# A change to a kernel

A Trainium2 kernel in raw Bass. Each change is traced through the code before it is run; then its result is given, and at the end why.

## The inputs

From the reference program:

~~~python
D_MODEL = 1024
BATCH = 1
SEQ = 1024
DEPTH = 1
CHUNK = 64
D_MIX = D_MODEL
D_CONV = D_MIX // 2
CONV_GROUPS = 8
CONV_WIDTH = 31
HEAD_DIM = 64
N_HEADS = (D_MIX - D_CONV) // HEAD_DIM
N_KV = 2
GROUP = N_HEADS // N_KV
WINDOW = 128
WINDOW_CHUNKS = WINDOW // CHUNK
IN_COLS = 2 * D_CONV + N_HEADS * HEAD_DIM + 2 * N_KV * HEAD_DIM
N_EXPERTS = 32
TOP_K = 4
D_FF = D_MODEL
SWIGLU_LIMIT = 7.0
SWIGLU_ALPHA = 1.702
EXPERT_BLOCK = 128
EPS = 1e-5
kernel_name = "hybrid_conformer_swa_sink_moe_block"
_drawn_inputs = setup_inputs
def setup_inputs(seed: int = 0) -> dict:
    key = jax.random.key(seed)
    ks = jax.random.split(key, 20)
    f32 = jnp.float32
    nrm = lambda k, shape, s: jax.random.normal(k, shape, f32) * s
    return {
        "x": nrm(ks[0], (BATCH, SEQ, D_MODEL), 1.0),
        "norm1_g": 1.0 + nrm(ks[1], (D_MODEL,), 0.02),
        "w_in": nrm(ks[2], (D_MODEL, IN_COLS), D_MODEL ** -0.5),
        "conv_w": nrm(ks[3], (CONV_WIDTH, D_CONV), CONV_WIDTH ** -0.5),
        "conv_b": nrm(ks[4], (D_CONV,), 0.02),
        "conv_ln_g": 1.0 + nrm(ks[5], (D_CONV,), 0.02),
        "conv_ln_b": nrm(ks[6], (D_CONV,), 0.02),
        "q_norm_g": 1.0 + nrm(ks[7], (HEAD_DIM,), 0.02),
        "k_norm_g": 1.0 + nrm(ks[8], (HEAD_DIM,), 0.02),
        "sinks": nrm(ks[9], (N_HEADS,), 1.0),
        "w_out": nrm(ks[10], (D_MIX, D_MODEL), D_MIX ** -0.5),
        "norm2_g": 1.0 + nrm(ks[11], (D_MODEL,), 0.02),
        "router_w": nrm(ks[12], (D_MODEL, N_EXPERTS), D_MODEL ** -0.5),
        "router_b": nrm(ks[13], (N_EXPERTS,), 0.01),
        "w1": nrm(ks[14], (N_EXPERTS, D_MODEL, 2 * D_FF), D_MODEL ** -0.5),
        "b1": nrm(ks[15], (N_EXPERTS, 2 * D_FF), 0.02),
        "w2": nrm(ks[16], (N_EXPERTS, D_FF, D_MODEL), D_FF ** -0.5),
        "b2": nrm(ks[17], (N_EXPERTS, D_MODEL), 0.02),
    }
def setup_inputs(seed=0):
    import zlib
    import numpy as np
    out = dict(_drawn_inputs(seed))
    spreads = {}
    factors = {'q_norm_g': 6.055, 'k_norm_g': 3.577, 'sinks': 4.121, 'b1': 5.498, 'b2': 6.289}
    for name, (base, spread) in spreads.items():
        noise = np.random.default_rng([zlib.crc32(name.encode()), seed]).standard_normal(out[name].shape)
        drawn = base * np.exp(spread * noise) if base else spread * noise
        out[name] = __import__('jax').numpy.asarray(drawn.astype(out[name].dtype))
    for name, factor in factors.items():
        out[name] = (out[name] * factor).astype(out[name].dtype)
    return out
~~~

## The kernel

This version passes the check below. Parts that the changes do not touch are left out, as marked.

~~~python
from contextlib import ExitStack
import numpy as np
import concourse.bass as bass
from concourse import mybir
P = 128
SEQ, D = 1024, 1024
NT = SEQ // P
KD = D // P
D_CONV, WIDTH = 512, 31
CT = D_CONV // P
PAD = WIDTH - 1
HD, NH, NKV = 64, 8, 2
# ... lines 13 to 16 left out
NE, TOPK, FF = 32, 4, 1024
MT = FF // P
SLOTS = 256
WIDTHS = [128, 136, 144, 152, 176, 192, 256]
TQ = 64
QMAX = NE + SEQ * TOPK // SLOTS
# ... lines 23 to 26 left out
def hybrid_block(nc, x, norm1_g, w_in, conv_w, conv_b, conv_ln_g, conv_ln_b, q_norm_g, k_norm_g, sinks,
                 w_out, norm2_g, router_w, router_b, w1, b1, w2, b2, out):
    f32, bf16, i32, u32 = mybir.dt.float32, mybir.dt.bfloat16, mybir.dt.int32, mybir.dt.uint32
    ALU, ACT, AX = mybir.AluOpType, mybir.ActivationFunctionType, mybir.AxisListType
# ... lines 31 to 34 left out
    with ExitStack() as ctx:
        ctx.enter_context(nc.allow_non_contiguous_dma(reason="small constants"))
        def sb(name, shape, dt=f32):
            return ctx.enter_context(nc.sbuf_tensor(name, shape, dt))
# ... lines 39 to 53 left out
        xT = part(96, KD, SLOTS)
        act = part(104, MT, SLOTS)
        yT = part(112, KD, SLOTS)
        g1 = part(120, 2, SLOTS)
        sg = part(122, 2, SLOTS)
        l1 = part(124, 2, SLOTS)
        tt = part(126, 2, SLOTS)
# ... lines 61 to 68 left out
        S = part(9.5, NH, WIN)
        prob = part(15.5, NH, SLOTS)
# ... lines 71 to 95 left out
        ident = sb("ident", [P, P])
        ones_f = sb("ones_f", [P, P])
# ... lines 98 to 100 left out
        iota_s = sb("iota_s", [P, SLOTS], bf16)
        iota_e = sb("iota_e", [P, NE])
        tokcode = sb("tokcode", [P, NT, 2], bf16)
        tokid = sb("tokid", [P, NT])
        qcol = sb("qcol", [P, 1])
        cols = sb("cols", [P, 32 + CT * WIDTH])
        b1T = sb("b1T", [P, NE * 2 * MT])
        rw = sb("rw", [P, KD, NE])
        sink = sb("sink", [P, NH])
        rb = sb("rb", [P, NE])
        mhalf = sb("mhalf", [P, 16])
        ss = sb("ss", [P, 3, 16])
        rs = sb("rs", [P, 3, 16])
        mx = sb("mx", [P, NH])
        nmx = sb("nmx", [P, NH])
        sd = sb("sd", [P, NH])
        es = sb("es", [P, NH])
        den = sb("den", [P, NH])
        rden = sb("rden", [P, NH])
        lg = sb("lg", [P, NE])
        lgT = sb("lgT", [P, P])
        fold = sb("fold", [P, NE])
        top8 = sb("top8", [P, 8])
        ix8 = sb("ix8", [P, 8], u32)
        ixf = sb("ixf", [P, 8])
        mk = sb("mk", [P, 2, NE])
        eg = sb("eg", [P, NE])
        gg = sb("gg", [P, NE])
        gs = sb("gs", [P, 4])
        Mb = sb("Mb", [P, NT, NE], bf16)
        Mf = sb("Mf", [P, NT, NE])
        pos = sb("pos", [P, NT, NE])
        nE = sb("nE", [P, NE])
# ... lines 134 to 146 stand in the diff
        idf = sb("idf", [P, 4])
        idx_next = sb("idx_next", [P, 2], i32)
        first_rows = sb("first_rows", [2, 2], i32)
        idx_cur = sb("idx_cur", [P, 2], i32)
        gate_cur = sb("gate_cur", [P, 2])
        lnv = sb("lnv", [P, 2, NT // 2])
        lnr = sb("lnr", [P, 2, NT // 2])
        b1c = sb("b1c", [P, 2 * MT])
        G1, G2, CB, LG, LB, QG, KG, CW = 0, 8, 16, 20, 24, 28, 29, 32
        def col(c):
            return cols[:, c:c + 1]
        bank = [ctx.enter_context(nc.psum_tensor(f"bank{b}", [P, HALF], f32)) for b in range(8)]
        x_in = [sem(f"x_in{t}") for t in range(NT)]
        wcv_in, wqkv_in, wo_in = [sem(f"wcv_in{i}") for i in range(2)], sem("wqkv_in"), sem("wo_in")
        first_tap, gate_mm, val_mm, rden_ready, s_clear = (
            sem(n) for n in ("first_tap", "gate_mm", "val_mm", "rden_ready", "s_clear"))
        rows_in, small_in = sem("rows_in"), sem("small_in")
        xh_in = [sem(f"xh_in{i}") for i in range(2)]
        b2_in, ident_ready, consts = sem("b2_in"), sem("ident_ready"), sem("consts")
        cols_mm, cols_done, b1_mm, b1_done = sem("cols_mm"), sem("cols_done"), sem("b1_mm"), sem("b1_done")
        xsq, xss, xrs, u_ready = sem("xsq"), sem("xss"), sem("xrs"), sem("u_ready")
        ut_mm, ut_act, ut_dve = sem("ut_mm"), sem("ut_act"), sem("ut_dve")
        glu_mm, glu_ev, z_ready = sem("glu_mm"), sem("glu_ev"), sem("z_ready")
        q_mm, kv_mm, q_ev, kv_ev = sem("q_mm"), sem("kv_mm"), sem("q_ev"), sem("kv_ev")
        hss, hrs, qn_ready = sem("hss"), sem("hrs"), sem("qn_ready")
        qt_mm, qt_ev, s_mm, s_ev = sem("qt_mm"), sem("qt_ev"), sem("s_mm"), sem("s_ev")
        m_ready, e_ready, p_ready = sem("m_ready"), sem("e_ready"), sem("p_ready")
        pt_mm, pt_ev, o_mm, o_ev = sem("pt_mm"), sem("pt_ev"), sem("o_mm"), sem("o_ev")
        conv_done, mean_mm, cen_done, csq_done, var_mm = (sem(n) for n in (
            "conv_done", "mean_mm", "cen_done", "csq_done", "var_mm"))
        lvar, lrs, ln_mm, cn_done, mix_ready = (sem(n) for n in ("lvar", "lrs", "ln_mm", "cn_done", "mix_ready"))
        wo_mm, h_half, h_ready, h_sq, h_rs, v_ready = (sem(n) for n in (
            "wo_mm", "h_half", "h_ready", "h_sq", "h_rs", "v_ready"))
        vt_mm, vt_ev, lg_mm, lg_neg, eg_ready, gate_ready, mask_ready, lt_mm, lt_ev, fold_ready = (
            sem(n) for n in ("vt_mm", "vt_ev", "lg_mm", "lg_neg", "eg_ready", "gate_ready", "mask_ready", "lt_mm", "lt_ev",
                             "fold_ready"))
# ... lines 183 to 185 left out
        rank_mm, diag_ready, tab_mm, tab_ready = (sem(n) for n in ("rank_mm", "diag_ready", "tab_mm", "tab_ready"))
# ... lines 187 to 196 left out
        dve_own, act_own, pool_own, dve_loop = sem("dve_own"), sem("act_own"), sem("pool_own"), sem("dve_loop")
# ... lines 198 to 222 left out
        def load_b2(sp, e):
            src = b2[e:e + 1, :] if isinstance(e, int) else b2[ds(e, 1), :]
            sp.dma_start(b2_rows, src.to_broadcast([P, D])).then_inc(b2_in, 16)
        @block.sync
        def _(sp):
# ... lines 228 to 240 left out
            for i, (lo, n) in enumerate(((0, P), (P, D_CONV - P))):
# ... lines 242 to 275 left out
            sp.wait_ge(tab_ready, 1)
            n_pass = sp.value_load(tabI[0:1, 3 * TQ:3 * TQ + 1], min_val=NE, max_val=QMAX)
            with sp.Fori(1, n_pass) as q:
                e = sp.value_load(tabI[0:1, ds(q, 1)], min_val=0, max_val=NE - 1)
# ... lines 280 to 298 left out
                                        in_offset=bass.IndirectOffsetOnAxis(ap=idx_next[:, h:h + 1], axis=0)
                                        ).then_inc(gath_in[h], 16)
        def add_rows(pool, h, rows):
            n = rows.shape[0]
            pool.indirect_dma_start(out=out2, out_offset=bass.IndirectOffsetOnAxis(ap=idx_cur[0:n, h:h + 1], axis=0),
                                    in_=rows, in_offset=None, compute_op=ALU.add).then_inc(added[h], 16)
        @block.gpsimd
        def _(pool):
            own = [0]
            def link(ins):
                own[0] += 1
                ins.then_inc(pool_own, 1)
                pool.wait_ge(pool_own, own[0])
            def rsqrt_mean(dst, src, n, done):
                w = src.shape[-1]
                link(pool.tensor_scalar(src, src, 1.0 / n, EPS, ALU.mult, ALU.add))
                pool.tensor_tensor(dst, src, mhalf[:, 0:w], ALU.pow).then_inc(done, 1)
            link(pool.memset(ident[:], 0.0))
            link(pool.affine_select(out=ident[:], in_=ident[:], compare_op=ALU.not_equal, fill=1.0, base=0,
                                    pattern=[[-1, P]], channel_multiplier=1))
            pool.sem_inc(ident_ready, 1)
            link(pool.memset(mhalf[:, 0:16], -0.5))
            link(pool.memset(zT[:, :, 0:PAD], 0.0))
            for t in range(NT):
                pool.wait_ge(xss, t + 1)
                rsqrt_mean(rs[:, 0, t:t + 1], ss[:, 0, t:t + 1], D, xrs)
            link(pool.memset(ones_f[:], 1.0))
            link(pool.memset(ones_ln[:], 1.0 / D_CONV))
            link(pool.memset(ones_b[:], 1.0))
            link(pool.affine_select(out=tri_b[:], in_=ones_b[:], compare_op=ALU.is_gt, fill=0.0, base=0,
                                    pattern=[[1, P]], channel_multiplier=-1))
            link(pool.memset(kT[:, 0:CHUNK], 0.0))
            link(pool.memset(prob, 0.0))
# ... lines 332 to 342 stand in the diff
                pool.wait_ge(glu_ev, 2 * (i + 1))
                c, h = divmod(i, 2)
                pool.tensor_tensor(zT[:, c, PAD + h * HALF:PAD + (h + 1) * HALF], sigb[:, i % 2, :],
                                   valb[:, i % 2, :], ALU.mult).then_inc(z_ready, 1)
            def qk_rsqrt(s):
                pool.wait_ge(hss, s + 1)
                if s >= 1:
                    pool.wait_ge(qn_ready, s)
                rsqrt_mean(rs[:, 1, 0:10], ss[:, 1, 0:10], HD, hrs)
            pool.wait_ge(b1_mm, 1)
            pool.memset(S, NEG).then_inc(s_clear, 1)
            for i in range(EARLY):
                glu(i)
            qk_rsqrt(0)
            for s in ATTN:
                if s + 1 < NT:
                    qk_rsqrt(s + 1)
                if unit_of(s) is not None:
                    glu(unit_of(s))
            for h in range(2):
                pool.wait_ge(lvar, h + 1)
                pool.tensor_tensor(lnr[:, h, :], lnv[:, h, :], mhalf[:, 0:NT // 2], ALU.pow).then_inc(lrs, 1)
            for t in range(NT):
                pool.wait_ge(h_sq, t + 1)
                rsqrt_mean(rs[:, 2, t:t + 1], ss[:, 2, t:t + 1], D, h_rs)
            for i in range(2):
                pool.wait_ge(row_out[i], 16 * (NT // 2))
            gather(pool, 1)
            for i in range(4):
                pool.wait_ge(h_out[i], 16 * (NT // 4))
            link(pool.memset(zeros, 0.0))
            for i in range(2):
                pool.indirect_dma_start(out=out2, out_offset=bass.IndirectOffsetOnAxis(ap=first_rows[:, i:i + 1], axis=0),
                                        in_=zeros, in_offset=None, compute_op=ALU.add).then_inc(added[i], 16)
            pool.wait_ge(tab_ready, 1)
            n_pass = pool.value_load(tabI[0:1, 3 * TQ:3 * TQ + 1], min_val=NE, max_val=QMAX)
            with pool.Fori(0, n_pass) as q:
                over = pool.value_load(tabI[0:1, ds(q + TQ, 1)])
# ... lines 381 to 394 left out
        def act_pass(a, q, over):
# ... lines 396 to 401 left out
            def take_yT(d):
                a.wait_ge(y_mm, q8 + d + 1)
                a.activation(yT[:, d, :], bank[2 + d % 2][:, 0:SLOTS], ACT.Copy).then_inc(yT_ev, 1)
# ... lines 405 to 435 left out
        def _(a):
            own = [0]
            def link(ins):
                own[0] += 1
                ins.then_inc(act_own, 1)
                a.wait_ge(act_own, own[0])
            def rows(v, n):
                return v.rearrange("(r c) -> r c", r=n)
            small = [(rows_b1, b1.rearrange("e (m c) -> (e m) c", c=P).rearrange("(g r) c -> r g c", r=P)),
                     (rw[:], router_w.rearrange("(k p) e -> p k e", p=P)),
                     (sink[:], rows(sinks, 1).to_broadcast([P, NH])),
                     (rb[:], rows(router_b, 1).to_broadcast([P, NE]))]
# ... lines 448 to 603 left out
            def gate_exp(t):
                a.wait_ge(lg_neg, t + 1)
                a.activation(eg[:], lg[:], ACT.Exp, bias=gs[:, 0:1]).then_inc(eg_ready, 1)
# ... lines 607 to 631 left out
            for i in range(4):
                a.wait_ge(xt_mm, i + 1)
                for k in (2 * i, 2 * i + 1):
                    last = a.activation(xT[:, k, :], bank[6 + i % 2][:, (k % 2) * SLOTS:(k % 2 + 1) * SLOTS], ACT.Copy,
# ... lines 636 to 638 left out
            a.wait_ge(tab_ready, 1)
            n_pass = a.value_load(tabI[0:1, 3 * TQ:3 * TQ + 1], min_val=NE, max_val=QMAX)
            with a.Fori(0, n_pass) as q:
                over = a.value_load(tabI[0:1, ds(q + 64, 1)])
                act_pass(a, q, over)
        OWN = 32
        def dve_pass(v, q, e, e_next, prep, one_hots, take_idx, take_xT):
            q8 = v.snap(q * 8)
            q32 = v.snap(q * OWN)
            own = [0]
            def link(ins):
                own[0] += 1
                ins.then_inc(dve_loop, 1)
                v.wait_ge(dve_loop, q32 + own[0])
            link(v.tensor_copy(b1c[:], b1T[:, ds(e * (2 * MT), 2 * MT)]))
            def hidden_a(m):
# ... lines 655 to 658 left out
                v.tensor_scalar(g1[:, r, :], bank[r][:, 0:SLOTS], b1c[:, m:m + 1], LIMIT, ALU.add, ALU.min
                                ).then_inc(g1_ready, 1)
                v.tensor_scalar(l1[:, r, :], bank[r][:, SLOTS:], b1c[:, MT + m:MT + m + 1], LIMIT + 1.0,
                                ALU.add, ALU.min).then_inc(hid_free, 1)
            def hidden_b(m):
                r = m % 2
                v.wait_ge(sg_ready, q8 + m + 1)
                own[0] += 1
                v.tensor_tensor(tt[:, r, :], g1[:, r, :], sg[:, r, :], ALU.mult).then_inc(dve_loop, 1)
                v.wait_ge(dve_loop, q32 + own[0])
                v.sem_inc(sg_free, 1)
                v.scalar_tensor_tensor(act[:, m, :], l1[:, r, :], 1.0 - LIMIT, tt[:, r, :], ALU.max, ALU.mult
# ... lines 671 to 698 left out
            v.sem_inc(dve_loop, OWN - own[0])
            v.wait_ge(b2_in, q * 16 + 16)
            for b in range(2):
                if b == 1:
                    take_xT(q4, 3)
                v.wait_ge(yt_ev, q * 2 + b + 1)
                for h in range(2):
                    y = ytok[:, h, b * HALF:(b + 1) * HALF]
                    last = v.scalar_tensor_tensor(y, b2_rows[:, b * HALF:(b + 1) * HALF], gate_cur[:, h:h + 1], y,
                                                  ALU.mult, ALU.add)
            last.then_inc(y_ready, 1)
        @block.vector
        def _(v):
            own = [0]
            def link(ins):
                own[0] += 1
                ins.then_inc(dve_own, 1)
                v.wait_ge(dve_own, own[0])
            v.wait_ge(cols_mm, 1)
            v.tensor_copy(cols[:, 0:30], bank[4][:, 0:30])
            v.tensor_copy(cols[:, CW:CW + CT * WIDTH], bank[4][:, CW:CW + CT * WIDTH]).then_inc(cols_done, 1)
            def norm_x(t):
                v.wait_ge(xrs, t + 1)
                v.tensor_scalar(xin[:, t, :], xin[:, t, :], rs[:, 0, t:t + 1], None, ALU.mult).then_inc(u_ready, 1)
            def take_uT(g):
                h, k = divmod(g, KD)
                v.wait_ge(ut_mm, g + 1)
                v.tensor_scalar(uT[:, k, h * HALF:(h + 1) * HALF], bank[7][:], col(G1 + k), None, ALU.mult
                                ).then_inc(ut_dve, 1)
            for t in range(5):
                norm_x(t)
            v.wait_ge(cols_done, 1)
            for t in range(5, NT):
                take_uT(2 * t - 9)
                norm_x(t)
            for g in range(7, 2 * KD, 2):
# ... lines 735 to 744 stand in the diff
            v.wait_ge(b1_mm, 1)
            link(v.tensor_copy(b1T[:], bank[5][:]))
            b1v = b1T[:].rearrange("p (e s) -> p e s", e=NE)
            v.tensor_scalar_add(b1v[:, :, MT:], b1v[:, :, MT:], 1.0).then_inc(b1_done, 1)
            SPLIT = 16
            taps = [(0, 0, 1, j) for j in range(1, 1 + SPLIT)]
            taps += [(0, 0, 2, j) for j in range(1 + SPLIT, WIDTH)]
            taps += [(0, 1, 2, j) for j in range(1, 1 + SPLIT)]
            for c in range(1, CT):
                for h in range(2):
                    taps += [(c, h, h + 1, j) for j in range(1, WIDTH)]
            def tap(c, lo, hi, j):
                v.wait_ge(first_tap, 2 * c + hi)
                lo, n = lo * HALF, (hi - lo) * HALF
                out_ = cT[:, c, lo:lo + n]
                link(v.scalar_tensor_tensor(out_, zT[:, c, lo + j:lo + j + n], col(CW + c * WIDTH + j), out_,
                                            ALU.mult, ALU.add))
                if c == CT - 1 and j == WIDTH - 1:
                    v.sem_inc(conv_done, 1)
            def some_taps(n, blocks):
                halves = 0
                while taps and halves < 2 * n and 2 * taps[0][0] + taps[0][2] <= blocks:
                    halves += taps[0][2] - taps[0][1]
                    tap(*taps.pop(0))
            def norm_qk(s, blocks):
                v.wait_ge(q_ev, s + 1)
                v.tensor_reduce(ss[:, 1, 0:10], sq.rearrange("p (h d) -> p h d", d=HD), AX.X, ALU.add
                                ).then_inc(hss, 1)
                some_taps(2.5, blocks)
                v.wait_ge(hrs, s + 1)
                if s >= 1:
                    v.wait_ge(qt_mm, s)
                r = rs[:, 1, 0:10]
                v.tensor_tensor(qn[:, 0:GROUP], qs[:, 0:HALF].rearrange("p (g j d) -> p j g d", g=NKV, j=GROUP),
                                r[:, 0:NH].rearrange("p (g j) -> p j g", g=NKV).unsqueeze(3)
                                .to_broadcast([P, GROUP, NKV, HD]), ALU.mult)
                v.tensor_tensor(qn[:, GROUP], qs[:, HALF:HALF + P].rearrange("p (g d) -> p g d", g=NKV),
                                r[:, NH:10].unsqueeze(2).to_broadcast([P, NKV, HD]), ALU.mult).then_inc(qn_ready, 1)
            def softmax_a(s):
                v.wait_ge(s_ev, 4 * s + 4)
                link(v.tensor_reduce(mx[:], S, AX.X, ALU.max))
                link(v.tensor_tensor(mx[:], mx[:], sink[:], ALU.max))
                v.tensor_scalar_mul(nmx[:], mx[:], -1.0)
                v.tensor_tensor(sd[:], sink[:], mx[:], ALU.subtract).then_inc(m_ready, 1)
            def softmax_b(s):
                v.wait_ge(e_ready, s + 1)
                link(v.tensor_tensor(den[:], den[:], es[:], ALU.add))
                v.reciprocal(rden[:], den[:]).then_inc(rden_ready, 1)
            def center(h):
                v.wait_ge(mean_mm, h + 1)
                for c in range(CT):
                    t_ = cT[:, c, h * HALF:(h + 1) * HALF]
                    v.tensor_tensor(t_, t_, bank[5][:], ALU.subtract).then_inc(cen_done, 1)
# ... lines 798 to 800 left out
            def rescale(h):
                v.wait_ge(ln_mm, h + 1)
                v.wait_ge(cen_done, CT * (h + 1))
                for c in range(CT):
                    t_ = cT[:, c, h * HALF:(h + 1) * HALF]
                    v.tensor_tensor(t_, t_, bank[4][:], ALU.mult).then_inc(cn_done, 1)
# ... lines 807 to 834 left out
            def residual(t):
# ... lines 836 to 838 left out
                for b in range(2):
                    v.wait_ge(wo_mm, 2 * t + b + 1)
                    v.tensor_tensor(hb[:, t % 4, b * HALF:(b + 1) * HALF], bank[mixed_bank(t) + b][:],
                                    xh[:, t % 2, b * HALF:(b + 1) * HALF], ALU.add).then_inc(h_ready if b else h_half, 1)
            def norm_v(t):
# ... lines 844 to 846 left out
                v.tensor_scalar(vrow[:, t % 2, 0:D], hb[:, t % 4, :], rs[:, 2, t:t + 1], None, ALU.mult)
            def route(t):
                v.wait_ge(lg_mm, t + 1)
                v.wait_ge(h_rs, t + 1)
                link(v.scalar_tensor_tensor(lg[:], bank[6][:, P:P + NE], rs[:, 2, t:t + 1], rb[:], ALU.mult, ALU.add))
                link(v.max(top8[:], lg[:]))
                v.tensor_scalar_mul(gs[:, 0:1], top8[:, 0:1], -1.0).then_inc(lg_neg, 1)
                link(v.max_index(ix8[:], top8[:], lg[:]))
                link(v.tensor_copy(ixf[:], ix8[:]))
                link(v.tensor_scalar(mk[:, 0, :], iota_e[:], ixf[:, 0:1], None, ALU.is_equal))
                for k in range(1, TOPK):
                    dst = Mf[:, t, :] if k == TOPK - 1 else mk[:, k % 2, :]
                    link(v.scalar_tensor_tensor(dst, iota_e[:], ixf[:, k:k + 1], mk[:, (k - 1) % 2, :],
                                                ALU.is_equal, ALU.add))
                v.tensor_copy(Mb[:, t, :], Mf[:, t, :]).then_inc(mask_ready, 1)
                v.wait_ge(eg_ready, t + 1)
                link(v.tensor_tensor(gg[:], eg[:], Mf[:, t, :], ALU.mult))
                link(v.tensor_reduce(gs[:, 1:2], gg[:], AX.X, ALU.add))
                link(v.reciprocal(gs[:, 2:3], gs[:, 1:2]))
                v.tensor_scalar(vrow[:, t % 2, D:ROW], gg[:], gs[:, 2:3], None, ALU.mult).then_inc(gate_ready, 1)
            for t in range(NT + 1):
                if t < NT:
                    residual(t)
                    if t == 0:
                        deviation(1)
                        softmax_b(NT - 1)
                        rescale(1)
                    if t < NT - 1:
                        norm_v(t)
                if 1 <= t <= NT:
                    route(t - 1)
            v.wait_ge(rank_mm, 1)
            pos_mm = bank[0][:, 0:NT * NE].rearrange("p (t e) -> p t e", e=NE)
            link(v.tensor_copy(nE[:], bank[0][:, NT * NE:NT * NE + NE]))
            link(v.scalar_tensor_tensor(rka[:, :, 0], tokid[:], nE[:, 0:1], pos_mm[:, :, 0], ALU.add, ALU.subtract))
            link(v.tensor_tensor(rkd[:, :, 0], pos_mm[:, :, 0], rka[:, :, 0], ALU.subtract))
            link(v.tensor_tensor(rkd[:, :, 0], rkd[:, :, 0], Mf[:, :, 0], ALU.mult))
            link(v.tensor_tensor(r8[:], rka[:, :, 0], rkd[:, :, 0], ALU.add))
            def prep(ranks, base):
                return v.tensor_scalar(r8[:], ranks, base, None, ALU.subtract)
            def one_hots():
                for t in range(NT):
                    last = v.tensor_scalar(onehot[:, t, :], iota_s[:], r8[:, t:t + 1], None, ALU.is_equal)
                last.then_inc(oh_ready, 1)
            one_hots()
            v.tensor_copy(pos[:], pos_mm)
            def take_idx():
                halves = idf[:].rearrange("p (h c) -> p c h", c=2)
                return v.tensor_copy(idf[:], bank[6][:, 0:4]), lambda: v.scalar_tensor_tensor(
                    idx_next[:], halves[:, 0], float(P), halves[:, 1], ALU.mult, ALU.add)
            v.wait_ge(idx_mm, 1)
# ... lines 898 to 959 stand in the diff
                    last = v.tensor_scalar(xT[:, k, :], bank[6][:, (k % 2) * SLOTS:(k % 2 + 1) * SLOTS],
                                           col(G2 + k), None, ALU.mult)
                last.then_inc(xt_ev, 1)
            v.sem_inc(hid_free, 2)
            v.sem_inc(sg_free, 2)
            link(v.tensor_tensor(rka[:], tokid[:].unsqueeze(2).to_broadcast([P, NT, NE]), pos[:], ALU.subtract))
            link(v.tensor_tensor(rka[:], rka[:], nE[:].unsqueeze(1).to_broadcast([P, NT, NE]), ALU.add))
            link(v.tensor_tensor(rkd[:], pos[:], rka[:], ALU.subtract))
            link(v.tensor_tensor(rkd[:], rkd[:], Mf[:], ALU.mult))
            link(v.tensor_tensor(rank[:], rka[:], rkd[:], ALU.add))
            for i in range(4):
                v.wait_ge(h_out[i], 16 * (NT // 4))
            v.wait_ge(tab_ready, 1)
            n_pass = v.value_load(tabI[0:1, 3 * TQ:3 * TQ + 1], min_val=NE, max_val=QMAX)
            with v.Fori(0, n_pass) as q:
                e = v.value_load(tabI[0:1, ds(q, 1)])
                e_next = v.value_load(tabI[0:1, ds(q + 1, 1)])
                dve_pass(v, q, e, e_next, prep, one_hots, take_idx, take_xT)
        def pe_pass(pe, q, n, halves, slots_to_tokens, trans_x):
            mm = pe.matmul
            q2, q4, q8 = pe.snap(q * 2), pe.snap(q * 4 + 4), pe.snap(q * 8)
            q16, q32 = pe.snap(q * 16 + 16), pe.snap(q * 32 + 32)
            for m in range(MT):
                if m % 4 == 0:
                    pe.wait_ge(w1_in[m // 4], q32)
                pe.wait_ge(hid_free, q8 + m + 1)
                for side in range(2):
                    lo = side * FF + m * P
                    for k in range(KD):
                        if m == 0 and side == 0 and k % 2 == 0:
                            pe.wait_ge(xt_ev, q4 - 3 + k // 2)
                        last = mm(bank[m % 2][:, side * SLOTS:side * SLOTS + n],
# ... lines 992 to 996 left out
            def down(d, ms):
# ... lines 998 to 1001 left out
                for m in ms:
                    if d == 0 or (d == 1 and m == MT - 1):
                        pe.wait_ge(act_ready, q8 + m + 1)
                    last = mm(bank[2 + d % 2][:, 0:n],
# ... lines 1006 to 1009 left out
            def trans_y(d):
# ... lines 1011 to 1016 left out
                pe.transpose(bank[4 + d // 4][:, c:c + P], yT[:, d, 0:P], ident[:])
                last = pe.transpose(bank[7][:, c:c + P], yT[:, d, P:], ident[:])
                if d % 4 == 3:
                    last.then_inc(yt_mm, 1)
            def down_rows(b, ms):
# ... lines 1022 to 1024 left out
                for m in ms:
                    if b == 0:
                        pe.wait_ge(act_ready, q8 + m + 1)
                    last = mm(bank[4 + b][:], act[:, m, 0:P], w2_sb[:, m, b * HALF:(b + 1) * HALF],
# ... lines 1029 to 1070 left out
        def _(pe):
            mm = pe.matmul
            pe.wait_ge(ident_ready, 1)
            pe.wait_ge(rows_in, 16 * N_ROWS)
            pe.transpose(bank[4][:, 0:30], rows30[0:30, :], ident[0:30, 0:30])
            for c in range(CT):
                last = pe.transpose(bank[4][:, CW + c * WIDTH:CW + (c + 1) * WIDTH], rows_cw[0:WIDTH, c * P:(c + 1) * P],
                                    ident[0:WIDTH, 0:WIDTH])
            last.then_inc(cols_mm, 1)
            def trans_u(h):
                pe.wait_ge(u_ready, 4 * (h + 1))
                for g in range(h * KD, (h + 1) * KD):
                    if g >= 2:
                        pe.wait_ge(ut_act if g % 2 == 0 else ut_dve, g // 2)
                    for t in range(4):
                        last = pe.transpose(bank[6 + g % 2][:, t * P:(t + 1) * P],
                                            xin[:, 4 * h + t, (g % KD) * P:(g % KD + 1) * P], ident[:])
                    last.then_inc(ut_mm, 1)
            def gated(i, side, dst):
                c, h = divmod(i, 2)
                lo = side * D_CONV + c * P
                for k in range(KD):
                    last = mm(dst[:], w_cv[:, k, lo:lo + P], uT[:, k, h * HALF:(h + 1) * HALF],
                              start=k == 0, stop=k == KD - 1)
                return last
            for i in range(EARLY):
# ... lines 1097 to 1099 left out
                else:
                    pe.wait_ge(small_in, 16 * N_SMALL)
                    for g in range(4):
                        last = pe.transpose(bank[5][:, g * P:(g + 1) * P], rows_b1[:, g, :], ident[:])
# ... lines 1104 to 1117 left out
            def proj_q(s):
# ... lines 1119 to 1123 left out
                for k in range(KD):
                    last = mm(bank[4][:], uT[:, k, s * P:(s + 1) * P], w_qkv[:, k, 0:HALF], start=k == 0,
                              stop=k == KD - 1)
                last.then_inc(q_mm, 1)
            def proj_kv(s):
# ... lines 1129 to 1133 left out
                for k in range(KD):
                    last = mm(bank[5][:, 0:2 * P], uT[:, k, s * P:(s + 1) * P], w_qkv[:, k, HALF:QKV], start=k == 0,
                              stop=k == KD - 1)
                last.then_inc(kv_mm, 1)
            def trans_q(s):
# ... lines 1139 to 1142 left out
                for j in range(GROUP):
                    pe.transpose(bank[6][:, j * P:(j + 1) * P], flat[:, j, :], ident[:])
                if s >= 1 and unit_of(s - 1) is not None:
                    pe.wait_ge(glu_ev, 2 * unit_of(s - 1) + 2)
                pe.transpose(bank[7][:, 0:P], flat[:, GROUP, :], ident[:]).then_inc(qt_mm, 1)
            def scores(s):
# ... lines 1149 to 1151 left out
                for b in range(4):
# ... lines 1153 to 1156 left out
                    for h in (2 * b, 2 * b + 1):
                        g, j = divmod(h, GROUP)
                        last = mm(bank[b][:, (h % 2) * WIN:(h % 2 + 1) * WIN], qT[g * HD:(g + 1) * HD, j, :],
                                  kT[g * HD:(g + 1) * HD, s * P:s * P + WIN], start=True, stop=True)
                    last.then_inc(s_mm, 1)
            def trans_p(s):
                pe.wait_ge(p_ready, s + 1)
                for g in range(NKV):
                    for j in range(GROUP):
                        last = pe.transpose(bank[g][:, j * P:(j + 1) * P], prob[:, g * GROUP + j, P:2 * P], ident[:])
# ... lines 1167 to 1171 left out
                for h in range(NH):
                    last = pe.transpose(bank[older_bank(s)][:, h * CHUNK:(h + 1) * CHUNK], prob[0:CHUNK, h, 0:P],
                                        ident[0:CHUNK, 0:CHUNK])
                last.then_inc(pt_mm, 1)
            def weigh_v(s):
                pe.wait_ge(pt_ev, 3 * s + 3)
                for g in range(NKV):
                    o = bank[o_bank(s)][g * HD:(g + 1) * HD, :]
                    last = mm(o, vv[:, s, g * HD:(g + 1) * HD], PTc[:, g * GROUP:(g + 1) * GROUP, :],
                              start=True, stop=s == 0)
                    if s >= 1:
                        last = mm(o.rearrange("p (j q) -> p j q", j=GROUP)[:, :, 0:CHUNK],
# ... lines 1184 to 1186 left out
            def out_half(t, part_, sides=(0, 1)):
# ... lines 1188 to 1200 left out
                for b in sides:
                    for i in range(CT):
                        src = (aT if part_ == 0 else cT)[:, i, t * P:(t + 1) * P]
                        k = i + (CT if part_ == 0 else 0)
                        last = mm(bank[mixed_bank(t) + b][:], src, w_o[:, k, b * HALF:(b + 1) * HALF],
# ... lines 1206 to 1208 left out
            def mean_sum(h, lo, hi):
# ... lines 1210 to 1215 left out
                for c in range(lo, hi):
                    last = mm(bank[5][:], ones_ln[:], cT[:, c, h * HALF:(h + 1) * HALF], start=c == 0, stop=c == CT - 1)
                if hi == CT:
                    last.then_inc(mean_mm, 1)
            def var_sum(h):
# ... lines 1221 to 1225 left out
                for t in range(NT // 2):
                    for c in range(CT):
                        last = mm(bank[4][:, t:t + 1], sqT[:, c, t * P:(t + 1) * P], ones_ln[:, 0:1], start=c == 0,
                                  stop=c == CT - 1)
                last.then_inc(var_mm, 1)
            def spread(h):
                pe.wait_ge(lrs, h + 1)
                for t in range(NT // 2):
                    last = pe.transpose(bank[4][:, t * P:(t + 1) * P], lnr[:, h, t:t + 1].to_broadcast([P, P]), ident[:])
# ... lines 1235 to 1263 left out
            pe.wait_ge(fold_ready, 1)
            def fold_logits(u):
                pe.wait_ge(lt_ev, u + 1)
                mm(bank[6][:, P:P + NE], lgT[:], fold[:], start=True, stop=True).then_inc(lg_mm, 1)
            for t in range(NT + 1):
# ... lines 1269 to 1271 left out
                if 1 <= t <= NT:
# ... lines 1273 to 1277 left out
                    for b in range(2):
# ... lines 1279 to 1281 left out
                        for k in range(4):
                            c = 4 * b + k
                            last = pe.transpose(bank[4 + b][:, k * P:(k + 1) * P],
                                                hb[:, u % 4, c * P:(c + 1) * P], ident[:])
# ... lines 1286 to 1301 left out
                if 1 <= t <= NT:
# ... lines 1303 to 1306 left out
                    for j in range(2):
                        for g in range(4):
                            last = mm(bank[6][g * NE:(g + 1) * NE, 0:P], rw[:, 4 * j + g, :], vT[:, 4 * j + g, :],
                                      start=j == 0, stop=j == 1)
                    last.then_inc(lt_mm, 1)
                if t == 1:
                    trans_p(NT - 1)
                    weigh_v(NT - 1)
            fold_logits(NT - 1)
            def rank_terms(t, us):
                for u in us:
                    pe.wait_ge(mask_ready, u + 1)
                    last = mm(bank[0][:, t * NE:(t + 1) * NE], tri_b[:] if u == t else ones_b[:], Mb[:, u, :],
                              start=u == 0, stop=u == min(t, NT - 1))
                return last
            pe.wait_ge(h_ready, NT)
            for t in range(NT - 1):
                rank_terms(t, range(t + 1))
            rank_terms(NT, range(NT))
            rank_terms(NT - 1, range(NT)).then_inc(rank_mm, 1)
            def slots_to_tokens(n):
                pe.wait_ge(oh_ready, n)
                for h in range(2):
                    for t in range(NT):
                        last = mm(bank[6][:, 2 * h:2 * h + 2], onehot[:, t, h * P:(h + 1) * P], tokcode[:, t, :],
                                  start=t == 0, stop=t == NT - 1)
                last.then_inc(idx_mm, 1)
            def trans_x(before, i, halves=2):
                if i >= 1:
                    pe.wait_ge(xt_ev, before + i)
                for k in (2 * i, 2 * i + 1):
                    for h in range(halves):
                        last = pe.transpose(bank[6][:, (k % 2) * SLOTS + h * P:(k % 2) * SLOTS + (h + 1) * P],
# ... lines 1340 to 1347 stand in the diff
                for k in (2 * i, 2 * i + 1):
                    last = pe.transpose(bank[6 + i % 2][:, (k % 2) * SLOTS + h * P:(k % 2) * SLOTS + (h + 1) * P],
                                        gath[:, h, k * P:(k + 1) * P], ident[:])
                if h == 1:
                    last.then_inc(xt_mm, 1)
            for h in range(2):
# ... lines 1354 to 1361 stand in the diff
            n_laps = pe.value_load(tabI[0:1, 3 * TQ + 1:3 * TQ + 2], min_val=1, max_val=2)
            for h in range(2):
                first_x(3, h)
            done = pe.alloc_register("passes_done")
            pe.reg_mov(done, 0)
            with pe.Fori(0, n_laps) as lap:
                lap_base = pe.snap(lap * (len(WIDTHS) * P))
                def passes(begin, end, n, halves):
                    with pe.Fori(begin, end):
                        q = pe.snap(done, min_val=0, max_val=QMAX - 1)
                        pe_pass(pe, q, n, halves, slots_to_tokens, trans_x)
                        pe.reg_add(done, done, 1)
                for i, n in enumerate(WIDTHS):
                    first = pe.snap(done, min_val=0, max_val=QMAX)
                    entry = pe.value_load(tabI[0:1, ds(first + 2 * TQ, 1)])
                    entry = pe.snap(entry - lap_base)
                    with pe.If(entry < (i + 1) * P):
                        length = pe.snap(entry - i * P, min_val=1, max_val=QMAX)
                        if i > 0:
                            passes(0, length, n, 2)
                        else:
                            with pe.If(length > 1):
                                passes(1, length, n, 1)
                            passes(0, 1, n, 2)
_INS = ["x", "norm1_g", "w_in", "conv_w", "conv_b", "conv_ln_g", "conv_ln_b", "q_norm_g", "k_norm_g", "sinks",
        "w_out", "norm2_g", "router_w", "router_b", "w1", "b1", "w2", "b2"]
def kernel(**inputs):
    import concourse.bacc as bacc
    from concourse.bass_utils import run_bass_kernel_spmd
    nc = bacc.Bacc("TRN2", target_bir_lowering=False, num_devices=1)
    arrays, args = {}, []
    for name in _INS:
        a = np.ascontiguousarray(inputs[name])
# ... lines 1395 to 1400 left out
~~~

## The check

Each version is built for the chip and then run in the instruction-level simulator with its race detector on. The run must end, and the outputs must be finite and agree with the reference within bounds. A version can fail by a data race, a semaphore race, a deadlock, NaN or inf, wrong values, a read of memory that it has not written, or a refusal by the build. The simulator fills memory that was never written with NaN and refuses most reads of bytes that still belong to an earlier tile.

## Change 1, to the kernel above

~~~diff
--- before.py
+++ after.py
@@ -134,13 +134,15 @@
         rka = sb("rka", [P, NT, NE])
         rkd = sb("rkd", [P, NT, NE])
         rank = sb("rank", [P, NT, NE])
-        cum = sb("cum", [P, 2, 16 + NE])
-        tb = sb("tb", [P, 3, NE])
-        tc = sb("tc", [P, 16])
-        limits = sb("limits", [P, len(WIDTHS) - 1])
-        diag = sb("diag", [P, 4 * TQ + 4])
-        iota_q = sb("iota_q", [P, TQ])
-        trow = sb("trow", [P, 3, TQ])
+        cand = sb("cand", [P, 5, P])
+        given = sb("given", [P, P])
+        least = sb("least", [P, P])
+        iota_c = sb("iota_c", [P, P])
+        dead = sb("dead", [P, 1])
+        wraps = sb("wraps", [P, 1])
+        place = sb("place", [P, TQ])
+        tc = sb("tc", [P, 9])
+        diag = sb("diag", [P, 4 * TQ])
         tabI = sb("tabI", [P, 3 * TQ + 4], i32)
         baseB = sb("baseB", [P, 64])
         r8 = sb("r8", [P, NT])
@@ -332,11 +334,11 @@
             for dst, pattern, cm in ((iota_s[:], [[1, SLOTS]], 0), (iota_e[:], [[1, NE]], 0),
                                      (tokcode[:, :, 0], [[1, NT]], 0), (tokcode[:, :, 1], [[0, NT]], 1),
                                      (tokid[:], [[P, NT]], 1), (qcol[:], [[0, 1]], 1),
-                                     (iota_q[:], [[1, TQ]], 0)):
+                                     (iota_c[:], [[1, P]], 0), (given[:], [[SLOTS, P // NE], [0, NE]], 0)):
                 link(pool.iota(dst, pattern=pattern, base=0, channel_multiplier=cm,
                                allow_small_or_imprecise_dtypes=True))
-            for i, n in enumerate(WIDTHS[:-1]):
-                pool.memset(limits[:, i:i + 1], float(n))
+            link(pool.memset(least[:], 0.0))
+            link(pool.memset(least[:, 0:NE], -1.0))
             link(pool.iota(first_rows[:], pattern=[[2, 2]], base=0, channel_multiplier=1))
             pool.sem_inc(consts, 1)
             def glu(i):
@@ -735,10 +737,11 @@
                 take_uT(g)
             v.wait_ge(ident_ready, 1)
             v.tensor_reduce(fold[:], ident[:].rearrange("p (g e) -> p e g", g=4), AX.X, ALU.add).then_inc(fold_ready, 1)
-            v.memset(cum[:], 0.0)
-            v.memset(diag[:, 4 * TQ:], 0.0)
             v.wait_ge(consts, 1)
-            link(v.tensor_scalar(tc[:, 10:11], qcol[:], float(TQ), 1000.0, ALU.is_ge, ALU.mult))
+            v.wait_ge(dve_own, own[0])
+            link(v.tensor_tensor(lg[:], fold[:], iota_e[:], ALU.mult))
+            link(v.tensor_reduce(tc[:, 0:1], lg[:], AX.X, ALU.add))
+            link(v.tensor_scalar(tc[:, 1:2], qcol[:], tc[:, 0:1], float(SLOTS // NE), ALU.subtract, ALU.mult))
             v.wait_ge(small_in, 16 * N_SMALL)
             for k in range(KD):
                 v.tensor_scalar(rw[:, k, :], rw[:, k, :], col(G2 + k), None, ALU.mult)
@@ -898,62 +901,44 @@
             first, second = take_idx()
             link(first)
             second().then_inc(idx_ready, 1)
-            link(v.tensor_scalar(tb[:, 0, :], nE[:], float(SLOTS), 1.0, ALU.is_gt, ALU.add))
-            link(v.scalar_tensor_tensor(tb[:, 1, :], nE[:], 2.0 * SLOTS, tb[:, 0, :], ALU.is_gt, ALU.add))
-            link(v.scalar_tensor_tensor(cum[:, 0, 16:], nE[:], 3.0 * SLOTS, tb[:, 1, :], ALU.is_gt, ALU.add))
-            for i in range(5):
-                k = 1 << i
-                link(v.tensor_tensor(cum[:, (i + 1) % 2, 16:], cum[:, i % 2, 16:], cum[:, i % 2, 16 - k:16 + NE - k],
-                                     ALU.add))
-            last_pass = cum[:, 1, 16:]
-            link(v.tensor_scalar(tb[:, 0, :], last_pass, qcol[:], None, ALU.is_le))
-            link(v.tensor_tensor(tb[:, 1, :], tb[:, 0, :], last_pass, ALU.mult))
-            v.tensor_reduce(tc[:, 0:1], tb[:, 0, :], AX.X, ALU.add)
-            link(v.tensor_reduce(tc[:, 1:2], tb[:, 1, :], AX.X, ALU.max))
-            link(v.tensor_scalar(tb[:, 0, :], iota_e[:], tc[:, 0:1], None, ALU.is_equal))
-            link(v.tensor_tensor(tb[:, 1, :], tb[:, 0, :], nE[:], ALU.mult))
-            v.tensor_reduce(tc[:, 2:3], tb[:, 1, :], AX.X, ALU.add)
-            link(v.tensor_tensor(tc[:, 3:4], qcol[:], tc[:, 1:2], ALU.subtract))
-            link(v.tensor_scalar_mul(tc[:, 3:4], tc[:, 3:4], float(SLOTS)))
-            link(v.tensor_tensor(tc[:, 4:5], tc[:, 2:3], tc[:, 3:4], ALU.subtract))
-            link(v.tensor_scalar(tb[:, 0, 0:len(WIDTHS) - 1], limits[:], tc[:, 4:5], None, ALU.is_lt))
-            link(v.tensor_reduce(tc[:, 5:6], tb[:, 0, 0:len(WIDTHS) - 1], AX.X, ALU.add))
-            link(v.tensor_scalar_min(tc[:, 0:1], tc[:, 0:1], float(NE - 1)))
-            of_pass = ident[:, 0:TQ]
-            keys, circ, hits = trow[:, 0, :], trow[:, 1, :], trow[:, 2, :]
-            EXPERT, BASE, TIER, VALID, OWN_KEY, AT, RUN, PAST, WRAP, PACK = 0, 3, 5, 6, 7, 8, 9, 10, 11, 12
+            ROUNDS = P // NE
+            left, tier, circ, keys, hits = (cand[:, i, :] for i in range(5))
+            EXPERT, BASE, OWN_KEY, OWN_CIRC, AT, RUN, WRAP, TIER, PACK = range(9)
             def t1(c):
                 return tc[:, c:c + 1]
-            link(v.tensor_scalar(t1(VALID), qcol[:], last_pass[:, NE - 1:NE], None, ALU.is_lt))
-            link(v.tensor_scalar(t1(AT), t1(VALID), -float(TQ), float(TQ), ALU.mult, ALU.add))
-            link(v.tensor_tensor(t1(TIER), t1(TIER), t1(AT), ALU.add))
-            v.tensor_scalar(diag[:, 0:TQ], of_pass, t1(TIER), None, ALU.mult).then_inc(diag_ready, 1)
+            link(v.tensor_tensor(left.rearrange("p (j e) -> p j e", j=ROUNDS), nE[:].unsqueeze(1).to_broadcast([P, ROUNDS, NE]),
+                                 given[:].rearrange("p (j e) -> p j e", j=ROUNDS), ALU.subtract))
+            link(v.tensor_scalar(tier, left, float(WIDTHS[0]), None, ALU.is_gt))
+            for n in WIDTHS[1:-1]:
+                link(v.scalar_tensor_tensor(tier, left, float(n), tier, ALU.is_gt, ALU.add))
+            link(v.tensor_tensor(hits, left, least[:], ALU.is_le))
+            link(v.scalar_tensor_tensor(tier, hits, float(TQ), tier, ALU.mult, ALU.add))
+            v.tensor_reduce(dead[:], hits, AX.X, ALU.add)
+            link(v.tensor_scalar(circ, tier, tier[:, 0:1], None, ALU.subtract))
+            link(v.tensor_scalar(keys, circ, 0.0, float(len(WIDTHS)), ALU.is_lt, ALU.mult))
+            v.tensor_reduce(wraps[:], keys, AX.X, ALU.max)
+            link(v.tensor_tensor(circ, circ, keys, ALU.add))
+            link(v.scalar_tensor_tensor(keys, circ, float(P), iota_c[:], ALU.mult, ALU.add))
+            link(v.tensor_tensor(hits, keys, ident[:], ALU.mult))
+            link(v.tensor_reduce(t1(OWN_KEY), hits, AX.X, ALU.add))
+            v.tensor_scalar(t1(OWN_CIRC), t1(OWN_KEY), qcol[:], 1.0 / P, ALU.subtract, ALU.mult)
+            link(v.tensor_scalar(hits, keys, t1(OWN_KEY), None, ALU.is_lt))
+            link(v.tensor_reduce(t1(AT), hits, AX.X, ALU.add))
+            link(v.tensor_scalar(hits, circ, t1(OWN_CIRC), None, ALU.is_equal))
+            v.tensor_reduce(t1(RUN), hits, AX.X, ALU.add)
+            link(v.tensor_tensor(t1(WRAP), t1(OWN_CIRC), tier[:, 0:1], ALU.add))
+            link(v.scalar_tensor_tensor(t1(PACK), t1(WRAP), float(P), t1(RUN), ALU.mult, ALU.add))
+            link(v.tensor_scalar(t1(TIER), t1(WRAP), float(len(WIDTHS)), -float(len(WIDTHS)), ALU.is_ge, ALU.mult))
+            link(v.tensor_tensor(t1(TIER), t1(TIER), t1(WRAP), ALU.add))
+            link(v.tensor_scalar(place[:], iota_c[:, 0:TQ], t1(AT), None, ALU.is_equal))
+            for i, c in enumerate((EXPERT, TIER, PACK, BASE)):
+                last = v.tensor_scalar(diag[:, i * TQ:(i + 1) * TQ], place[:], t1(c), None, ALU.mult)
+            last.then_inc(diag_ready, 1)
             v.wait_ge(tab_mm, 1)
-            link(v.tensor_copy(hits, bank[1][:, 0:TQ]))
-            link(v.tensor_scalar(circ, hits, hits[:, 0:1], None, ALU.subtract))
-            link(v.tensor_scalar(keys, circ, 0.0, float(len(WIDTHS)), ALU.is_lt, ALU.mult))
-            link(v.tensor_tensor(circ, circ, keys, ALU.add))
-            link(v.scalar_tensor_tensor(keys, circ, float(TQ), iota_q[:], ALU.mult, ALU.add))
-            link(v.tensor_tensor(circ, keys, of_pass, ALU.mult))
-            link(v.tensor_reduce(t1(OWN_KEY), circ, AX.X, ALU.add))
-            link(v.tensor_scalar(circ, keys, t1(OWN_KEY), None, ALU.is_lt))
-            link(v.tensor_reduce(t1(AT), circ, AX.X, ALU.add))
-            link(v.tensor_scalar(circ, hits, t1(TIER), None, ALU.is_equal))
-            link(v.tensor_reduce(t1(RUN), circ, AX.X, ALU.add))
-            link(v.tensor_scalar(diag[:, 4 * TQ:4 * TQ + 1], t1(TIER), hits[:, 0:1], None, ALU.is_lt))
-            link(v.scalar_tensor_tensor(t1(WRAP), diag[:, 4 * TQ:4 * TQ + 1], float(len(WIDTHS)), t1(TIER), ALU.mult,
-                                        ALU.add))
-            link(v.scalar_tensor_tensor(t1(PACK), t1(WRAP), float(P), t1(RUN), ALU.mult, ALU.add))
-            link(v.tensor_tensor(t1(AT), t1(AT), t1(PAST), ALU.add))
-            link(v.tensor_scalar(circ, iota_q[:], t1(AT), None, ALU.is_equal))
-            for i, c in enumerate((EXPERT, TIER, PACK, BASE)):
-                last = v.tensor_scalar(diag[:, i * TQ:(i + 1) * TQ], circ, t1(c), None, ALU.mult)
-            last.then_inc(diag_ready, 1)
-            v.wait_ge(tab_mm, 2)
             v.tensor_copy(tabI[:, 0:3 * TQ], bank[1][:, 0:3 * TQ])
             v.tensor_copy(baseB[:], bank[1][:, 3 * TQ:4 * TQ])
-            v.tensor_scalar(tabI[:, 3 * TQ + 1:3 * TQ + 2], bank[1][:, 4 * TQ:4 * TQ + 1], 0.0, 1.0, ALU.is_gt, ALU.add)
-            v.tensor_copy(tabI[:, 3 * TQ:3 * TQ + 1], last_pass[:, NE - 1:NE]).then_inc(tab_ready, 1)
+            v.tensor_scalar(tabI[:, 3 * TQ + 1:3 * TQ + 2], wraps[:], 0.0, 1.0, ALU.is_gt, ALU.add)
+            v.tensor_scalar(tabI[:, 3 * TQ:3 * TQ + 1], dead[:], -1.0, float(P), ALU.mult, ALU.add).then_inc(tab_ready, 1)
             def take_xT(before, i):
                 v.wait_ge(xt_mm, before + i + 1)
                 for k in (2 * i, 2 * i + 1):
@@ -1340,8 +1325,6 @@
                                             gath[:, h, k * P:(k + 1) * P], ident[:])
                 last.then_inc(xt_mm, 1)
             slots_to_tokens(1)
-            pe.wait_ge(diag_ready, 1)
-            mm(bank[1][:, 0:TQ], ones_f[:], diag[:, 0:TQ], start=True, stop=True).then_inc(tab_mm, 1)
             def first_x(i, h):
                 if i >= 2 and h == 0:
                     pe.wait_ge(xt_ev, i - 1)
@@ -1354,8 +1337,9 @@
                 pe.wait_ge(gath_in[h], 16)
                 for i in range(2):
                     first_x(i, h)
-            pe.wait_ge(diag_ready, 2)
-            mm(bank[1][:, 0:4 * TQ + 4], ones_f[:], diag[:], start=True, stop=True).then_inc(tab_mm, 1)
+                if h == 0:
+                    pe.wait_ge(diag_ready, 1)
+                    mm(bank[1][:, 0:4 * TQ], ones_f[:], diag[:], start=True, stop=True).then_inc(tab_mm, 1)
             for h in range(2):
                 first_x(2, h)
             pe.wait_ge(tab_ready, 1)
~~~

### Trace

1. Hunks in order.
   - Allocation: `cum`, `tb`, `limits`, `iota_q`, `trow` go. `cand`, `given`, `least`, `iota_c`, `dead`, `wraps`, `place` come. `tc` shrinks to 9 columns and `diag` to 4*TQ.
   - Pool constants: the iotas now fill `iota_c` and `given`, and memsets fill `least`, before `consts`.
   - Vector prologue: the two memsets go. A wait on `dve_own`, a product `lg = fold * iota_e`, a reduce into `tc[:, 0:1]` and an affine into `tc[:, 1:2]` come.
   - Vector table: pass-major arithmetic is replaced by 128 candidates. `diag_ready` and `tab_mm` are each raised once instead of twice.
   - Tensor engine: the first table matmul into `bank[1]` is removed, and the second moves after the h == 0 `first_x` calls.

2. Space. `cand` is 5*128*4 = 2560 bytes per partition, and `given`, `least` and `iota_c` are 512 each. Against this go `cum` (384), `tb` (384), `trow` (768) and smaller tiles. Growth is about 2.8 KiB; the total cannot be formed, since other allocations are left out.

3. Pool constants. `given` has pattern [[256, 4], [0, 32]], giving 256*j for candidate 32j+e. `least` is zeroed under a `link`, then columns 0..31 become -1 under another, so the overwrite is ordered. Each is linked before `pool.sem_inc(consts, 1)`, and the Vector queue has `v.wait_ge(consts, 1)`. The new constants are therefore written before they are read.

4. Vector prologue, the new reads. The writer is `v.tensor_reduce(fold[:], ident[:]..., AX.X, ALU.add).then_inc(fold_ready, 1)`. It raises `fold_ready`, not `dve_own`. The next datapath instruction is now `link(v.tensor_tensor(lg[:], fold[:], iota_e[:], ALU.mult))`, which reads `fold` on the same engine. Question: does anything between them wait for the reduce to finish?

   Two waits stand there. `v.wait_ge(consts, 1)` is met by Pool's increment. Pool waits on `xss` items and its own links before that, never on `fold_ready`, so it says nothing about the reduce. It may be satisfied long before the reduce issues.

   The other is `v.wait_ge(dve_own, own[0])`. Count `own[0]`: `own = [0]` at the top of this function. Then come two `tensor_copy` calls into `cols` without `link`, `norm_x` with `u_ready`, `take_uT` with `ut_dve`, and the fold reduce. None calls `link`; the first call is the `lg` product itself. So the wait is for `dve_own >= 0`, true at once.

5. Is queue order enough? The Trainium skill's Vector engine page states that the DRAIN after each op does not make a same-engine read-after-write safe. It measured stale reads between two consecutive ops with no semaphore and treats such a dependency as needing one. The surrounding code behaves accordingly: the `cols` copies are followed by `v.wait_ge(cols_done, 1)` on this same engine before `col(G1 + k)` is used. Before the change this queue did not read `fold` here; its reader was the tensor engine behind `pe.wait_ge(fold_ready, 1)`. The two removed memsets, which touched other tiles, also stood between. Now the 32 columns of `fold` are written and read back to back with nothing ordering them. This is an unordered write and read of SBUF, on every schedule.

6. The rest of the prologue. `tc[:, 0:1]` is linked, and it is p mod 32. Then `(qcol - tc0) * 8` gives 0, 256, 512, 768 for p = 0, 32, 64, 96: the base of each round. The values are right if `fold` is. `lg` is scratch until `route(0)` rewrites it, and the links order that.

7. Table arithmetic. `left` = nE - given, and `tier` counts the limits exceeded, 0..6. Round 0 has least -1, so `left >= 0` is never dead, and every expert gets a pass. Dead ones gain 64. `n_pass` = 128 - dead, matching `QMAX` = 48 at most. `circ` is tier minus candidate 0's tier, plus 7 if negative; `keys` = circ*128 + index is unique, so `AT` is a rank. Live candidates rank first, since a dead one has circ >= 58. `place` covers ranks 0..63, so slots past `n_pass` hold dead candidates with expert ids within 0..31, and `e_next` at the end stays in bounds. A dead `PACK` is at least 64*128, so no tier's `If` accepts it. For a live wrapped candidate `WRAP` is 7 or more, matched by `lap_base` of 7*128.

8. Unlinked instructions there. `dead` reads `hits`, and `wraps` reads `keys`; later linked instructions stand before any overwrite, and each link waits on a later op of an engine the PSUM page calls strict FIFO. `OWN_CIRC` is unlinked but two links precede its first use in the `is_equal`. `RUN` is followed by the linked `WRAP` before `PACK` reads it. These hold, which sets the `fold` read apart.

9. Semaphores and the tensor engine. `diag_ready` rises once and `pe.wait_ge(diag_ready, 1)` is the single wait; `tab_mm` likewise. The Vector queue reaches `diag_ready` after `idx_ready`, with no wait on the tensor engine in between, so no cycle forms. `diag` is [128, 256] fp32, all four blocks written by the loop, and `bank[1][:, 0:256]` fits one 2 KiB bank. No read of the dropped columns at `4 * TQ` remains; `wraps` serves instead.

10. Weighing. The arithmetic, the single handshake and the constants hold as printed. One fault stands: the product into `lg` reads `fold` while the only candidate wait, `v.wait_ge(dve_own, own[0])`, waits for zero. It is met early, before any table value is used, and does not depend on timing. The forecast is that the race detector reports a data race on `fold`; wrong table values could come only as a consequence.

Verdict before the run: it fails with a data race (chance of passing: 7 in 100).

### Result

The version failed with a data race.

~~~text
RaceCondition: Single-core race (core 0)
READ(fold) without proper synchronization with prior op WRITE(fold) which is DVE instruction #19, but this READ is only synchronized with DVE instructions through #17.
Prior Instruction I-1314 : DVE TensorReduce wait:S[ident_ready]>=1 out=[dt.float32@fold_set:[[32, 128], [1, 32]]] in=[dt.float32@ident_set:[[128, 128], [1, 32], [32, 4]]] op=AluOpType.add axis=AxisListType.X  update:S[fold_ready]++1
Current Instruction I-1317 : DVE TensorTensor wait:S[dve_own]>=0 out=[dt.float32@lg_set:[[32, 128], [1, 32]]] in=[dt.float32@fold_set:[[32, 128], [1, 32]], dt.float32@iota_e_set:[[32, 128], [1, 32]]] op=AluOpType.mult  update:S[dve_own]++1
~~~

## Trying a fix

Step 4 of the trace found this fault. The WRITE, DVE instruction #19, is the `TensorReduce` I-1314 that raises `fold_ready`; the READ, I-1317, waits for `dve_own` >= 0 and is covered only through #17. The wait has to name `fold_ready` instead.

~~~diff
--- before.py
+++ after.py
@@ -739,5 +739,5 @@
             v.tensor_reduce(fold[:], ident[:].rearrange("p (g e) -> p e g", g=4), AX.X, ALU.add).then_inc(fold_ready, 1)
             v.wait_ge(consts, 1)
-            v.wait_ge(dve_own, own[0])
+            v.wait_ge(fold_ready, 1)
             link(v.tensor_tensor(lg[:], fold[:], iota_e[:], ALU.mult))
             link(v.tensor_reduce(tc[:, 0:1], lg[:], AX.X, ALU.add))
~~~

The reduce itself raises `fold_ready` to 1, so the product into `lg` starts only after `fold` is written. The tensor engine's own wait on `fold_ready` is for at least 1 and is undisturbed; no count or space changes, and no cycle forms because the reduce stands earlier in the queue. The table's unlinked writes have links before their reads. The remaining risk is a fault in the table or in left-out lines that the early stop hid. Chance of passing: 88 in 100.

The patched version passed the check.

The pass confirms that the wait on `fold_ready` closes the one race reported and that the simulator finds no second fault in the table behind it; the patched version was not run on a chip. The patch cures the fault: the product into `lg` now waits for the reduce's own increment. It adds no more order than this read needs and gives up no part of the change. The printed lines show no other place to mend.

## Why change 1 failed

The deciding rule is that of the Trainium skill's Vector engine page, which step 5 names: queue order and the DRAIN do not make a same-engine read-after-write safe, so the reader needs a wait or an explicit drain, for instance a wait on an increment carried by the writer, or by a later Vector compute instruction between the writer and the reader, as the links of step 8 do. Before the change `fold` was read by the tensor engine, behind `pe.wait_ge(fold_ready, 1)`.

A chip could be harmed: a stale `fold` would give wrong values in `tc[:, 0:1]` and `tc[:, 1:2]`. On a chip: not run.

The trace in hindsight. Steps 4 and 5 decided it: counting `own[0]` as 0 showed the wait to be empty, and the Vector engine page made the adjacent read unsafe.

Step 2 is false: "Growth is about 2.8 KiB". The new tiles take 2560 + 1536 + 8 + 256 + 36 + 1024 = 5420 bytes per partition. The old ones take 384 + 384 + 64 + 24 + 1040 + 256 + 768 = 2920. Growth is 2500 bytes, about 2.4 KiB before any padding.

The patched version differs from the failing one only in the wait, so its pass supports, for the simulator and the inputs checked, what steps 7 to 9 concluded on the candidate arithmetic, the unlinked reduces and the single `tab_mm` handshake.

To carry over. When a change adds a same-engine Vector read of a tile, find an increment carried by the writer, or by a Vector compute instruction that stands after it and before the read, and check that a wait counts it, directly or through other engines, or that an explicit drain stands between. A wait on a running link counter covers nothing that stands after the last `link` call, and is empty if no `link` call has yet counted.
